# SBUF placement: spacer tiles between pools and a wider stride for the split-weight slots

A Trainium2 kernel in Tile, reviewed for correctness before it was run.

## The reference

~~~python
import jax, jax.numpy as jnp
from jax import lax
import numpy as np
D_MODEL = 1024
BATCH = 1
SEQ = 512
DEPTH = 1
MLSTM_HEADS = 4
MLSTM_HEAD_DIM = D_MODEL // 8
MLSTM_WIDTH = MLSTM_HEADS * MLSTM_HEAD_DIM
HGRN_HEADS = 4
HGRN_HEAD_DIM = D_MODEL // 8
HGRN_WIDTH = HGRN_HEADS * HGRN_HEAD_DIM
MIX_WIDTH = MLSTM_WIDTH + HGRN_WIDTH
CONV_WIDTH = 4
MLSTM_CHUNK = 64
HGRN_CHUNK = 16
D_FF = ((8 * D_MODEL // 3 + 255) // 256) * 256
FFN_RESIDUAL_WEIGHT = 0.5
EPS = 1e-6
N_MOD = 9
M_NEG = -1e30
PROJ_SPLITS = [MLSTM_WIDTH, MLSTM_WIDTH, MLSTM_WIDTH, MLSTM_WIDTH, 2 * MLSTM_HEADS,
               HGRN_WIDTH, HGRN_WIDTH, HGRN_WIDTH, HGRN_WIDTH]
PROJ_WIDTH = sum(PROJ_SPLITS)
PROJ_IDX = list(np.cumsum(PROJ_SPLITS)[:-1])
kernel_name = "hymba_mlstm_hgrn2_macaron_layer"
def rmsnorm(x, g):
    xf = x.astype(jnp.float32)
    y = xf * lax.rsqrt(jnp.mean(xf * xf, axis=-1, keepdims=True) + EPS)
    return (y * g.astype(jnp.float32)).astype(x.dtype)
def head_rmsnorm(h, g, n_heads):
    B, S, W = h.shape
    hf = h.astype(jnp.float32).reshape(B, S, n_heads, W // n_heads)
    hf = hf * lax.rsqrt(jnp.mean(hf * hf, axis=-1, keepdims=True) + EPS)
    return hf.reshape(B, S, W) * g.astype(jnp.float32)
def split_heads(a, n_heads):
    B, S, W = a.shape
    return a.reshape(B, S, n_heads, W // n_heads).transpose(0, 2, 1, 3)
def merge_heads(a):
    B, H, S, dh = a.shape
    return a.transpose(0, 2, 1, 3).reshape(B, S, H * dh)
def to_chunks(a, L):
    B, H, S = a.shape[:3]
    return jnp.moveaxis(a.reshape(B, H, S // L, L, *a.shape[3:]), 2, 0)
def from_chunks(a):
    nc, B, H, L, d = a.shape
    return jnp.moveaxis(a, 0, 2).reshape(B, H, nc * L, d)
def causal_dwconv(x, w, b):
    C = x.shape[-1]
    y = lax.conv_general_dilated(x, w.astype(x.dtype)[:, None, :], window_strides=(1,),
                                 padding=[(CONV_WIDTH - 1, 0)],
                                 dimension_numbers=('NWC', 'WIO', 'NWC'),
                                 feature_group_count=C)
    return y + b.astype(x.dtype)
def mlstm_chunkwise(q, k, v, log_i, log_f):
    B, H, S, dh = q.shape
    L = MLSTM_CHUNK
    causal = jnp.tril(jnp.ones((L, L), dtype=bool))
    xs = (to_chunks(q, L), to_chunks(k, L), to_chunks(v, L), to_chunks(log_i, L), to_chunks(log_f, L))
    def step(carry, inp):
        C, n, m = carry
        qb, kb, vb, li, lf = inp
        bcum = jnp.cumsum(lf, axis=-1)
        d = bcum[..., :, None] - bcum[..., None, :] + li[..., None, :]
        d = jnp.where(causal, d, -jnp.inf)
        inter = bcum + m[..., None]
        m_t = jnp.maximum(inter, jnp.max(d, axis=-1))
        w = jnp.exp(d - m_t[..., None])
        a = jnp.exp(inter - m_t)
        s = jnp.einsum('bhtd,bhsd->bhts', qb, kb) * w
        num = a[..., None] * jnp.einsum('bhtd,bhde->bhte', qb, C) + jnp.einsum('bhts,bhse->bhte', s, vb)
        den = a * jnp.einsum('bhtd,bhd->bht', qb, n) + jnp.sum(s, axis=-1)
        h = num / jnp.maximum(jnp.abs(den), jnp.exp(-m_t))[..., None]
        m_new = m_t[..., -1]
        g = jnp.exp(bcum[..., -1:] - bcum + li - m_new[..., None])
        decay = jnp.exp(bcum[..., -1] + m - m_new)
        C_new = decay[..., None, None] * C + jnp.einsum('bhs,bhsd,bhse->bhde', g, kb, vb)
        n_new = decay[..., None] * n + jnp.einsum('bhs,bhsd->bhd', g, kb)
        return (C_new, n_new, m_new), h
    init = (jnp.zeros((B, H, dh, dh), jnp.float32), jnp.zeros((B, H, dh), jnp.float32),
            jnp.full((B, H), M_NEG, jnp.float32))
    _, hs = lax.scan(step, init, xs)
    return from_chunks(hs)
def hgrn2_chunkwise(q, k, v, log_f):
    B, H, S, dk = q.shape
    dv = v.shape[-1]
    L = HGRN_CHUNK
    causal = jnp.tril(jnp.ones((L, L), dtype=bool))[:, :, None]
    xs = (to_chunks(q, L), to_chunks(k, L), to_chunks(v, L), to_chunks(log_f, L))
    def step(Sst, inp):
        qb, kb, vb, gb = inp
        bc = jnp.cumsum(gb, axis=2)
        inter = jnp.einsum('bhtc,bhce->bhte', qb * jnp.exp(bc), Sst)
        dec = jnp.exp(jnp.where(causal, bc[:, :, :, None, :] - bc[:, :, None, :, :], -jnp.inf))
        att = jnp.einsum('bhtc,bhsc,bhtsc->bhts', qb, kb, dec)
        o = inter + jnp.einsum('bhts,bhse->bhte', att, vb)
        S_new = jnp.exp(bc[:, :, -1])[..., None] * Sst + jnp.einsum(
            'bhsc,bhse->bhce', kb * jnp.exp(bc[:, :, -1:] - bc), vb)
        return S_new, o
    _, os = lax.scan(step, jnp.zeros((B, H, dk, dv), jnp.float32), xs)
    return from_chunks(os)
def swiglu(y, w_gate, w_up, w_down):
    return (jax.nn.silu(y @ w_gate) * (y @ w_up)) @ w_down
def token_mix(y, w_in, conv_w, conv_b, gate_b, mnorm_g, lb, hnorm_g, w_out):
    f32 = jnp.float32
    p = y @ w_in
    mq, mk, mv, mo, mif, hq, hf, hi, hg = jnp.split(p, PROJ_IDX, axis=-1)
    qk = jax.nn.silu(causal_dwconv(jnp.concatenate([mq, mk], axis=-1), conv_w, conv_b))
    mq, mk = jnp.split(qk, 2, axis=-1)
    q = split_heads(mq, MLSTM_HEADS).astype(f32)
    k = split_heads(mk, MLSTM_HEADS).astype(f32) * (MLSTM_HEAD_DIM ** -0.5)
    v = split_heads(mv, MLSTM_HEADS).astype(f32)
    gates = (mif.astype(f32) + gate_b.astype(f32)).transpose(0, 2, 1)
    log_i = gates[:, :MLSTM_HEADS]
    log_f = jax.nn.log_sigmoid(gates[:, MLSTM_HEADS:])
    hm = merge_heads(mlstm_chunkwise(q, k, v, log_i, log_f))
    out_m = head_rmsnorm(hm, mnorm_g, MLSTM_HEADS) * jax.nn.sigmoid(mo.astype(f32))
    fgate = lb.astype(f32) + (1.0 - lb.astype(f32)) * jax.nn.sigmoid(hf.astype(f32))
    hq_ = split_heads(jax.nn.silu(hq.astype(f32)), HGRN_HEADS)
    hk_ = split_heads(1.0 - fgate, HGRN_HEADS)
    hv_ = split_heads(hi.astype(f32), HGRN_HEADS)
    hlf = split_heads(jnp.log(fgate), HGRN_HEADS)
    ho = merge_heads(hgrn2_chunkwise(hq_, hk_, hv_, hlf))
    out_h = head_rmsnorm(ho, hnorm_g, HGRN_HEADS) * jax.nn.silu(hg.astype(f32))
    merged = jnp.concatenate([out_m, out_h], axis=-1).astype(y.dtype)
    return merged @ w_out
def setup_inputs(seed: int = 0) -> dict:
    key = jax.random.key(seed)
    ks = jax.random.split(key, 32)
    nrm = jax.random.normal
    D, F = D_MODEL, D_FF
    def gain(k, n):
        return 1.0 + 0.05 * nrm(k, (DEPTH, n), jnp.float32)
    forget_bias = jnp.linspace(3.0, 6.0, MLSTM_HEADS, dtype=jnp.float32)[None, :] \
        + 0.1 * nrm(ks[14], (DEPTH, MLSTM_HEADS), jnp.float32)
    input_bias = 0.1 * nrm(ks[15], (DEPTH, MLSTM_HEADS), jnp.float32)
    return {
        "x": nrm(ks[0], (BATCH, SEQ, D), jnp.float32),
        "c": nrm(ks[1], (BATCH, D), jnp.float32),
        "ada_w": 0.5 * (D ** -0.5) * nrm(ks[2], (DEPTH, D, N_MOD * D), jnp.float32),
        "ada_b": 0.02 * nrm(ks[3], (DEPTH, N_MOD * D), jnp.float32),
        "ffn1_pre_g": gain(ks[4], D),
        "ffn1_post_g": gain(ks[5], D),
        "ffn1_w_gate": (D ** -0.5) * nrm(ks[6], (DEPTH, D, F), jnp.float32),
        "ffn1_w_up": (D ** -0.5) * nrm(ks[7], (DEPTH, D, F), jnp.float32),
        "ffn1_w_down": (F ** -0.5) * nrm(ks[8], (DEPTH, F, D), jnp.float32),
        "mix_pre_g": gain(ks[9], D),
        "mix_post_g": gain(ks[10], D),
        "w_in": (D ** -0.5) * nrm(ks[11], (DEPTH, D, PROJ_WIDTH), jnp.float32),
        "mlstm_conv_w": (CONV_WIDTH ** -0.5) * nrm(ks[12], (DEPTH, CONV_WIDTH, 2 * MLSTM_WIDTH), jnp.float32),
        "mlstm_conv_b": 0.02 * nrm(ks[13], (DEPTH, 2 * MLSTM_WIDTH), jnp.float32),
        "mlstm_gate_b": jnp.concatenate([input_bias, forget_bias], axis=-1),
        "mlstm_norm_g": gain(ks[16], MLSTM_WIDTH),
        "hgrn_lb_logits": nrm(ks[17], (DEPTH + 1, HGRN_WIDTH), jnp.float32),
        "hgrn_norm_g": gain(ks[18], HGRN_WIDTH),
        "w_out": (MIX_WIDTH ** -0.5) * nrm(ks[19], (DEPTH, MIX_WIDTH, D), jnp.float32),
        "ffn2_pre_g": gain(ks[20], D),
        "ffn2_post_g": gain(ks[21], D),
        "ffn2_w_gate": (D ** -0.5) * nrm(ks[22], (DEPTH, D, F), jnp.float32),
        "ffn2_w_up": (D ** -0.5) * nrm(ks[23], (DEPTH, D, F), jnp.float32),
        "ffn2_w_down": (F ** -0.5) * nrm(ks[24], (DEPTH, F, D), jnp.float32),
    }
def reference(x, c, ada_w, ada_b, ffn1_pre_g, ffn1_post_g, ffn1_w_gate, ffn1_w_up, ffn1_w_down,
              mix_pre_g, mix_post_g, w_in, mlstm_conv_w, mlstm_conv_b, mlstm_gate_b, mlstm_norm_g,
              hgrn_lb_logits, hgrn_norm_g, w_out, ffn2_pre_g, ffn2_post_g, ffn2_w_gate, ffn2_w_up,
              ffn2_w_down):
    lb_all = jnp.cumsum(jax.nn.softmax(hgrn_lb_logits.astype(jnp.float32), axis=0), axis=0)
    sc = jax.nn.silu(c)
    h = x
    for l in range(DEPTH):
        mod = (sc @ ada_w[l] + ada_b[l])[:, None, :]
        (sh1, sc1, g1, sh2, sc2, g2, sh3, sc3, g3) = jnp.split(mod, N_MOD, axis=-1)
        y = rmsnorm(h, ffn1_pre_g[l]) * (1.0 + sc1) + sh1
        y = swiglu(y, ffn1_w_gate[l], ffn1_w_up[l], ffn1_w_down[l])
        h = h + FFN_RESIDUAL_WEIGHT * g1 * rmsnorm(y, ffn1_post_g[l])
        y = rmsnorm(h, mix_pre_g[l]) * (1.0 + sc2) + sh2
        y = token_mix(y, w_in[l], mlstm_conv_w[l], mlstm_conv_b[l], mlstm_gate_b[l], mlstm_norm_g[l],
                      lb_all[l], hgrn_norm_g[l], w_out[l])
        h = h + g2 * rmsnorm(y, mix_post_g[l])
        y = rmsnorm(h, ffn2_pre_g[l]) * (1.0 + sc3) + sh3
        y = swiglu(y, ffn2_w_gate[l], ffn2_w_up[l], ffn2_w_down[l])
        h = h + FFN_RESIDUAL_WEIGHT * g3 * rmsnorm(y, ffn2_post_g[l])
    return h
_drawn_inputs = setup_inputs
def setup_inputs(seed=0):
    import zlib
    import numpy as np
    out = dict(_drawn_inputs(seed))
    spreads = {}
    factors = {'ffn1_pre_g': 5.281,
     'ffn1_post_g': 7.062,
     'mix_pre_g': 3.129,
     'mix_post_g': 3.781,
     'mlstm_conv_b': 64.0,
     'mlstm_norm_g': 29.568,
     'hgrn_lb_logits': 2.881,
     'hgrn_norm_g': 5.207,
     'ffn2_pre_g': 5.844,
     'ffn2_post_g': 8.0}
    for name, (base, spread) in spreads.items():
        noise = np.random.default_rng([zlib.crc32(name.encode()), seed]).standard_normal(out[name].shape)
        drawn = base * np.exp(spread * noise) if base else spread * noise
        out[name] = __import__('jax').numpy.asarray(drawn.astype(out[name].dtype))
    for name, factor in factors.items():
        out[name] = (out[name] * factor).astype(out[name].dtype)
    return out
~~~

## The kernel before

This version passed the check below.

Parts that the change does not touch are left out, as marked.

~~~python
from contextlib import ExitStack
import concourse.bass as bass
import concourse.tile as tile
from concourse import mybir
from concourse._compat import with_exitstack
F32 = mybir.dt.float32
F32R = mybir.dt.float32r
U8 = mybir.dt.uint8
AF = mybir.ActivationFunctionType
ALU = mybir.AluOpType
AX = mybir.AxisListType
P = 128
T = 512
NT = T // P
D = 1024
KT = D // P
FF = 2816
NF = FF // P
NH = 4
EPS = 1e-6
START_F = 3
FF2_F = 3
@with_exitstack
def layer_kernel(ctx: ExitStack, tc: tile.TileContext, x, c, cols, gate_b,
                 ident_d, masks_d, causal_d, ada_w, wgu1, wd1, w_ft, w_vh, w_mv, w_out, wgu2, wd2, out):
    nc = tc.nc
    const = ctx.enter_context(tc.tile_pool(name="const", bufs=1))
    small = ctx.enter_context(tc.tile_pool(name="small", bufs=3))
    resid = ctx.enter_context(tc.tile_pool(name="resid", bufs=1))
    wraw = ctx.enter_context(tc.tile_pool(name="wraw", bufs=4))
    wsp = ctx.enter_context(tc.tile_pool(name="wsp", bufs=4))
    tmp = ctx.enter_context(tc.tile_pool(name="tmp", bufs=2))
    psum = ctx.enter_context(tc.tile_pool(name="psum", bufs=6, space=bass.MemoryType.PSUM))
    dram = ctx.enter_context(tc.tile_pool(name="dram", bufs=1, space=bass.MemoryType.DRAM))
    def mm_tile(name):
        return psum.tile([P, 512], F32, tag="mm", name=name)
    def tr_tile(name):
        return psum.tile([P, 512], F32, tag="tr", name=name, bufs=2)
    def tmp_tile(name):
        return tmp.tile([P, D], F32, tag="tmp", name=name)
    h = resid.tile([P, NT, D], F32, name="h")
    sc = const.tile([P, D], F32, name="sc")
    crow = small.tile([P, T], F32, tag="x2", name="crow")[0:2, :]
    nc.sync.dma_start(crow, c.rearrange("o (a b) -> (o a) b", a=2))
    for i in range(NT):
        nc.sync.dma_start(h[:, i, :], x[i * P:(i + 1) * P, :])
    col = const.tile([P, 176], F32, name="col")
    nc.scalar.dma_start(col, cols)
    ident = const.tile([P, P], F32, name="ident")
    nc.scalar.dma_start(ident, ident_d)
    mhalf = const.tile([P, NT], F32, name="mhalf")
    nc.gpsimd.memset(mhalf, -0.5)
    one = const.tile([P, 1], F32, name="one")
    nc.vector.memset(one, 1.0)
    sg = small.tile([P, T], F32, tag="x2", name="sg")[0:2, :]
    nc.scalar.activation(sg, crow, AF.Sigmoid)
    nc.vector.tensor_tensor(out=crow, in0=crow, in1=sg, op=ALU.mult)
    for q in range(2):
        pc = tr_tile(f"pc{q}")
        nc.tensor.matmul(pc, ident[0:2, q:q + 1].broadcast_to([2, P]), crow, start=True, stop=True)
        nc.vector.tensor_copy(sc[:, q * T:(q + 1) * T], pc)
    junk = small.tile([P, D], F32, tag="G", name="junk", bufs=1)
    bs1 = const.tile([P, 24], F32, name="bs1")
    nc.gpsimd.tensor_scalar(bs1, col[:, 24:48], 1.0, None, ALU.add)
    def unit(src, n, name, dst=None, park=None):
        if park is None:
            raw = wraw.tile([P, 1040], F32, tag="raw", name=f"r_{name}")[:, :n]
        else:
            raw = wsp.tile([P, 1040], F32, tag=park, name=f"r_{name}")[:, :n]
        nc.sync.dma_start(raw, src)
        if dst is None:
            hi = wsp.tile([P, 1040], F32R, tag="hi", name=f"h_{name}")[:, :n]
            lo = wsp.tile([P, 1040], F32R, tag="lo", name=f"l_{name}")[:, :n]
        else:
            hi, lo = dst
        nc.scalar.copy(hi, raw)
        nc.vector.tensor_tensor(out=lo, in0=raw, in1=hi.bitcast(F32), op=ALU.subtract)
        return hi, lo
    def mm3(ps, lhs, rhs, start, stop):
        nc.tensor.matmul(ps, lhs[0], rhs[0], start=start, stop=False)
        nc.tensor.matmul(ps, lhs[0], rhs[1], start=False, stop=False)
        nc.tensor.matmul(ps, lhs[1], rhs[0], start=False, stop=stop)
    modc = [const.tile([P, 3, KT], F32, name=f"modc{s}") for s in range(3)]
    def ada(s, kind, j):
        raw = wraw.tile([P, 1040], F32, tag="raw", name=f"a_{s}_{kind}_{j}")[:, :D]
        pieces = 2 if s + j == 0 and kind < 2 else 1
        for q in range(pieces):
            sl = slice(q * D // pieces, (q + 1) * D // pieces)
            nc.sync.dma_start(raw[:, sl], ada_w[(s * 3 + kind) * KT + j, :, sl])
        init = bs1[:, s * KT + j:s * KT + j + 1] if kind == 0 else col[:, 24 * (kind + 1) + s * KT + j:][:, 0:1]
        v = modc[s][:, kind, j:j + 1]
        parts = 4
        w = D // parts
        acc = v if parts == 1 else small.tile([P, 4], F32, tag="part", name=f"part{s}_{kind}_{j}")
        for q in range(parts):
            sl = slice(q * w, (q + 1) * w)
            nc.vector.tensor_tensor_reduce(out=raw[:, sl], in0=raw[:, sl], in1=sc[:, sl], scale=1.0,
                                           scalar=init if q == 0 else 0.0, op0=ALU.mult, op1=ALU.add,
                                           accum_out=acc[:, q:q + 1])
        if parts > 1:
            nc.vector.tensor_reduce(out=v, in_=acc[:, :parts], axis=AX.X, op=ALU.add)
    def ada_scale(s, j0=0, n=KT):
        v = modc[s][:, 0, j0:j0 + n]
        nc.vector.tensor_tensor(out=v, in0=v, in1=col[:, s * KT + j0:s * KT + j0 + n], op=ALU.mult)
    gates = {}
    def gate_rows(s):
        g = modc[s][:, 2, :]
        nc.vector.tensor_tensor(out=g, in0=g, in1=col[:, 152 + s * KT:152 + (s + 1) * KT], op=ALU.mult)
        nc.vector.tensor_scalar(g, g, (1.0 if s == 1 else 0.5) * float(D) ** 0.5, None, ALU.mult)
        gates[s] = dram.tile([1, D], F32, name=f"gd{s}")
        nc.sync.dma_start(gates[s].rearrange("o (j p) -> p (o j)", p=P), g)
    def gate_load(s):
        row, gates[s] = gates[s], small.tile([P, D], F32, tag="G", name=f"G{s}", bufs=1)
        nc.sync.dma_start(gates[s], row.broadcast_to([P, D]))
    def rstd_of(ss, n, w, name):
        r = small.tile([P, NT], F32, tag="rstd", name=name, bufs=6)[:, :w]
        nc.vector.tensor_scalar(r, ss, 1.0 / n, EPS, ALU.mult, ALU.add)
        nc.gpsimd.tensor_tensor(out=r, in0=r, in1=mhalf[:, :w], op=ALU.pow)
        return r
    def normed(i, s, halves=False):
        if halves:
            n = [small.tile([P, T], F32, tag="ysb", name=f"n{s}_{i}_{q}", bufs=4) for q in range(2)]
            t = junk
        else:
            t = tmp_tile(f"n{s}_{i}")
            n = [t[:, :T], t[:, T:]]
        ss = small.tile([P, 1], F32, tag="ss", name=f"ss{s}_{i}", bufs=6)
        nc.scalar.activation(t, h[:, i, :], AF.Square, accum_out=ss)
        r = small.tile([P, NT], F32, tag="rstd", name=f"rs{s}_{i}", bufs=6)[:, :1]
        nc.vector.tensor_scalar(r, ss, 1.0 / D, EPS, ALU.mult, ALU.add)
        nc.gpsimd.tensor_tensor(out=r, in0=r, in1=mhalf[:, :1], op=ALU.pow)
        if not halves:
            nc.vector.tensor_scalar(t, h[:, i, :], r, None, ALU.mult)
            return n
        for q in range(2):
            nc.scalar.activation(n[q], h[:, i, q * T:(q + 1) * T], AF.Copy, scale=r)
        return n
    ypool = ctx.enter_context(tc.tile_pool(name="ypool", bufs=1))
    def y_tiles(s):
        return (ypool.tile([P, KT, T], F32R, tag="yhi", name=f"yhi{s}"),
                ypool.tile([P, KT, T], F32R, tag="ylo", name=f"ylo{s}"))
    def y_token_tile(s, i, y, n):
        ts_ = slice(i * P, (i + 1) * P)
        for q in range(2):
            ps = tr_tile(f"pst{s}_{i}_{q}")
            pv = ps.rearrange("p (k t) -> p k t", k=4)
            for k4 in range(4):
                k = q * 4 + k4
                nc.tensor.transpose(pv[:, k4, :], n[q][:, k4 * P:(k4 + 1) * P], ident)
            yf = small.tile([P, T], F32, tag="x2", name=f"yf{s}_{i}_{q}").rearrange("p (a b) -> p a b", a=4)
            hv = y[0][:, q * 4:q * 4 + 4, ts_]
            for k4 in range(4):
                k = q * 4 + k4
                if q == 0:
                    nc.scalar.activation(yf[:, k4, :], pv[:, k4, :], AF.Identity,
                                         bias=modc[s][:, 1, k:k + 1], scale=modc[s][:, 0, k:k + 1])
                else:
                    nc.vector.tensor_scalar(yf[:, k4, :], pv[:, k4, :], modc[s][:, 0, k:k + 1],
                                            modc[s][:, 1, k:k + 1], ALU.mult, ALU.add)
            if q == 0:
                nc.vector.tensor_copy(hv, yf)
            else:
                nc.scalar.copy(hv, yf)
            nc.vector.tensor_tensor(out=y[1][:, q * 4:q * 4 + 4, ts_], in0=yf, in1=hv.bitcast(F32),
                                    op=ALU.subtract)
    def swiglu_evac(f, psg, psu, hT, tag):
        t = small.tile([P, T], F32, tag="x2", name=f"t{tag}_{f}")
        nc.scalar.activation(t, psg, AF.Sigmoid)
        nc.vector.tensor_tensor(out=t, in0=t, in1=psg, op=ALU.mult)
        nc.vector.tensor_tensor(out=t, in0=t, in1=psu, op=ALU.mult)
        nc.scalar.copy(hT[0][:, f, :], t)
        nc.vector.tensor_tensor(out=hT[1][:, f, :], in0=t, in1=hT[0][:, f, :].bitcast(F32), op=ALU.subtract)
    def k3(u):
        return tuple(v.rearrange("p (k n) -> p k n", k=KT) for v in u)
    def up_tile(f, wgu, y, hT, tag):
        us = [k3(unit(wgu[f, g], 1024, f"{tag}_{f}_{g}")) for g in range(2)]
        ps = [mm_tile(f"pu{tag}_{f}_{g}") for g in range(2)]
        for g in range(2):
            for k in range(KT):
                mm3(ps[g], (us[g][0][:, k, :], us[g][1][:, k, :]), (y[0][:, k, :], y[1][:, k, :]),
                    k == 0, k == KT - 1)
        swiglu_evac(f, ps[0], ps[1], hT, tag)
    def down(wd, hT, tag, s, nxt, n=NF, order=lambda f: f, pump=None, drain=None, rest=()):
        t0, ss0, later = [], [], []
        nu = n // 2
        for half in range(2):
            acc = [mm_tile(f"pd{tag}_{half}_{i}") for i in range(NT)]
            def step(u, i, v):
                for e in range(2):
                    f = order(2 * u + e)
                    mm3(acc[i], (hT[0][:, f, i * P:(i + 1) * P], hT[1][:, f, i * P:(i + 1) * P]),
                        (v[0][:, e, :], v[1][:, e, :]), u == 0 and e == 0, u == nu - 1 and e == 1)
            last = []
            for u in range(nu):
                v = unit(wd[half, u], 1024, f"d{tag}_{half}_{u}")
                v = tuple(a.rearrange("p (e n) -> p e n", e=2) for a in v)
                if rest:
                    rest.pop(0)()
                if u < nu - 4 or (drain and half == 0):
                    if drain and u == nu - 1:
                        drain()
                    for i in range(NT):
                        step(u, i, v)
                        if pump:
                            pump()
                else:
                    last.append((u, v))
            for i in range(NT):
                for n_, (u, v) in enumerate(last):
                    step(u, i, v)
                    if n_ == 0 and len(later) > 1:
                        later.pop(0)()
                if half == 0:
                    yt = small.tile([P, T], F32, tag="ysb", name=f"ysb{tag}_{i}", bufs=4)
                    ss = small.tile([P, 1], F32, tag="ssa", name=f"ssa{tag}_{i}", bufs=4)
                    nc.scalar.activation(yt, acc[i], AF.Square, accum_out=ss)
                    nc.vector.tensor_tensor(out=yt, in0=acc[i], in1=gates[s][:, 0:T], op=ALU.mult)
                    t0.append(yt)
                    ss0.append(ss)
                    continue
                post(tag, s, i, t0[i], acc[i], ss0[i], nxt is None)
                if nxt is not None:
                    nn = normed(i, nxt[0])
                    later.append(lambda i=i, nn=nn: y_token_tile(nxt[0], i, nxt[1], nn))
        return later
    def post(tag, s, i, t0, ps, ss0, final):
        ss1 = small.tile([P, 1], F32, tag="ss", name=f"ssb{tag}_{i}", bufs=6)
        t1 = small.tile([P, T], F32, tag="x2", name=f"t1{tag}_{i}")
        nc.scalar.activation(t1, ps, AF.Square, accum_out=ss1)
        r = small.tile([P, NT], F32, tag="rstd", name=f"rp{tag}_{i}", bufs=6)[:, :1]
        nc.vector.tensor_scalar(r, ss1, ss0, D * EPS, ALU.add, ALU.add)
        nc.gpsimd.tensor_tensor(out=r, in0=r, in1=mhalf[:, :1], op=ALU.pow)
        nc.vector.tensor_tensor(out=t1, in0=ps, in1=gates[s][:, T:D], op=ALU.mult)
        for q, t in enumerate((t0, t1)):
            hv = h[:, i, q * T:(q + 1) * T]
            nc.vector.scalar_tensor_tensor(out=hv, in0=t, scalar=r, in1=hv, op0=ALU.mult, op1=ALU.add)
            if final:
                nc.sync.dma_start(out[i * P:(i + 1) * P, q * T:(q + 1) * T], hv)
    def ffn1():
        with tc.tile_pool(name="hT1", bufs=1) as hp:
            hT = (hp.tile([P, NF, T], F32R, name="hThi1"), hp.tile([P, NF, T], F32R, name="hTlo1"))
            y = y_tiles(0)
            ns = [normed(i, 0, i >= 2) for i in range(NT)]
            dst, ps = [], []
            for v in range(2 * START_F):
                sl = slice(NF - 2 * (v + 1), NF - 2 * v)
                dst.append(tuple(a[:, sl, :].rearrange("p a b -> p (a b)") for a in hT))
            def prep(k):
                ada(0, 0, k)
                ada(0, 1, k)
                ada_scale(0, k, 1)
                pt = tr_tile(f"pts{k}")
                for i in range(NT):
                    nc.tensor.transpose(pt[:, i * P:(i + 1) * P], ns[i][k // 4][:, k % 4 * P:(k % 4 + 1) * P], ident)
                sca, shi = modc[0][:, 0, k:k + 1], modc[0][:, 1, k:k + 1]
                nc.scalar.activation(y[0][:, k, :], pt, AF.Identity, bias=shi, scale=sca)
                yf = small.tile([P, T], F32, tag="x2", name=f"yfs{k}")
                nc.scalar.activation(yf, pt, AF.Identity, bias=shi, scale=sca)
                nc.vector.tensor_tensor(out=y[1][:, k, :], in0=yf, in1=y[0][:, k, :].bitcast(F32), op=ALU.subtract)
            us = [k3(d) for d in dst]
            def first(v, k):
                if k == 0:
                    ps.append(mm_tile(f"ps_s{v}"))
                mm3(ps[v], (us[v][0][:, k, :], us[v][1][:, k, :]), (y[0][:, k, :], y[1][:, k, :]),
                    k == 0, k == KT - 1)
            def load(v, half):
                sl = slice(half * 512, (half + 1) * 512)
                unit(wgu1[v // 2, v % 2, :, sl], 512, f"s{v}_{half}", tuple(d[:, sl] for d in dst[v]),
                     park=("hi", "lo")[v % 2])
            nv = 2 * START_F
            prep(0)
            for v in range(3):
                load(v, 0)
            prep(1)
            for v in range(3):
                first(v, 0)
            for v in range(3, nv):
                load(v, 0)
            for v in range(3):
                first(v, 1)
            prep(2)
            for v in range(3, nv):
                first(v, 0)
                first(v, 1)
            prep(3)
            for v in range(3):
                load(v, 1)
            for v in range(nv):
                first(v, 2)
            prep(4)
            for v in range(3, nv):
                load(v, 1)
            for v in range(nv):
                first(v, 3)
            for k in range(4, KT):
                for v in range(nv):
                    first(v, k)
# ... lines 298 to 316 left out
    def mix(y, later):
        with ExitStack() as mc:
            mp = mc.enter_context(tc.tile_pool(name="mixp", bufs=1))
            def x2(name):
                return mp.tile([P, T], F32, tag="m2", name=name, bufs=9)
            def x2s(name):
                return small.tile([P, T], F32, tag="x2", name=name)
            def gate_tile(name):
                return small.tile([P, T], F32, tag="ysb", name=name, bufs=4)
            masks = mp.tile([P, KT, P], U8, name="masks")
# ... lines 327 to 329 left out
            causal = mp.tile([P, P], F32, name="causal")
            nc.sync.dma_start(causal, causal_d)
            gbias = mp.tile([P, 8], F32, name="gbias")
            nc.sync.dma_start(gbias, gate_b[0:1, :].broadcast_to([P, 8]))
            l0, l1 = col[:, 136:140], col[:, 140:144]
            lbt = mp.tile([P, 3, NH], F32, name="lbt")
# ... lines 336 to 341 left out
            lb = mp.tile([P, 2, NH], F32, name="lb")
# ... lines 343 to 365 left out
            vh = mp.tile([P, NT, T], F32, name="vh")
# ... lines 367 to 370 left out
                    u = us[k // 2]
                    mm3(ps, yk(k, i), (u[0][:, k % 2, :], u[1][:, k % 2, :]), k == 0, k == KT - 1)
                    if later and k == 1:
                        later.pop(0)()
                nc.scalar.copy(vh[:, i, :], ps)
            va = mp.tile([P, NT, NH, P + 1], F32, name="va")
            nc.gpsimd.memset(va[:, :, :, P:P + 1], 1.0)
            gat = mp.tile([P, NT, 8], F32, name="gat")
            mus = [tuple(a.rearrange("p (k n) -> p k n", k=2) for a in unit(w_mv[u], 1040, f"mv{u}")) for u in range(4)]
            for i in range(NT):
                psa, psb = mm_tile(f"pmva{i}"), mm_tile(f"pmvb{i}")
                for k in range(KT):
                    u = mus[k // 2]
                    mm3(psa[:, :256], yk(k, i), tuple(a[:, k % 2, 0:256] for a in u), k == 0, k == KT - 1)
                for k in range(KT):
                    u = mus[k // 2]
                    mm3(psb[:, :264], yk(k, i), tuple(a[:, k % 2, 256:520] for a in u), k == 0, k == KT - 1)
                nc.scalar.copy(va[:, i, 0:2, 0:P], psa[:, :256].rearrange("p (a b) -> p a b", a=2))
                nc.scalar.copy(va[:, i, 2:4, 0:P], psb[:, :256].rearrange("p (a b) -> p a b", a=2))
                nc.vector.tensor_tensor(out=gat[:, i, :], in0=psb[:, 256:264], in1=gbias, op=ALU.add)
            rowb = x2("rowb")[:NH, :]
            rowv = x2("rowv")[:NH, :]
            rowm = x2("rowm")[:NH, :]
            negm = x2("negm")[:NH, :]
            negm_d = dram.tile([NH, T], F32, name="negm_d")
            o4 = one[:NH, 0:1].broadcast_to([NH, T])
            lg = mp.tile([P, 2, NT, NH], F32, name="lg")
            vcol = mp.tile([P, 2, NT, NH], F32, name="vcol")
            def gates_a():
                fx = gat[:, :, 4:8]
                nc.scalar.activation(lg[:, 0], fx, AF.Abs)
                nc.scalar.activation(lg[:, 0], lg[:, 0], AF.Exp, scale=-1.0)
                nc.scalar.activation(lg[:, 1], lg[:, 0], AF.Ln, bias=1.0)
                nc.vector.scalar_tensor_tensor(out=lg[:, 0], in0=fx, scalar=0.0, in1=lg[:, 1], op0=ALU.min,
                                               op1=ALU.subtract)
            def gates_b():
                pli, plf = tr_tile("pli"), tr_tile("plf")
                for i in range(NT):
                    nc.tensor.transpose(pli[:NH, i * P:(i + 1) * P], gat[:, i, 0:4], ident)
                    nc.tensor.transpose(plf[:NH, i * P:(i + 1) * P], lg[:, 0, i, :], ident)
                nc.vector.tensor_tensor_scan(rowb, o4, plf[:NH, :], 0.0, ALU.mult, ALU.add)
                nc.vector.tensor_tensor(out=rowv, in0=pli[:NH, :], in1=rowb, op=ALU.subtract)
                nc.vector.tensor_tensor_scan(rowm, o4, rowv, -1e30, ALU.mult, ALU.max)
                nc.vector.tensor_scalar(negm, rowm, -1.0, None, ALU.mult)
                nc.sync.dma_start(negm_d, negm)
                nc.vector.tensor_tensor(out=rowb, in0=rowb, in1=rowm, op=ALU.add)
            def gates_c():
                pvm = tr_tile("pvm")
                pvv = pvm[:, :32].rearrange("p (a i n) -> p a i n", a=2, i=NT)
                for i in range(NT):
                    nc.tensor.transpose(pvv[:, 0, i, :], rowv[:, i * P:(i + 1) * P], ident[:NH, :NH])
                    nc.tensor.transpose(pvv[:, 1, i, :], rowb[:, i * P:(i + 1) * P], ident[:NH, :NH])
                nc.vector.tensor_copy(vcol[:, 0], pvv[:, 0])
                nc.scalar.activation(vcol[:, 1], pvv[:, 1], AF.Exp, scale=-1.0)
            gates_a()
            chains[1] += [lambda: None, gates_b, lambda: None, gates_c, lambda: None]
            mhi = mp.tile([P, KT, T], F32R, name="mhi")
            mlo = mp.tile([P, KT, T], F32R, name="mlo")
            def merge(c, o, gate):
                pt = tr_tile(f"pmt{c}")
                for i in range(NT):
                    nc.tensor.transpose(pt[:, i * P:(i + 1) * P], o[:, i * P:(i + 1) * P], ident)
                t = x2s(f"mt{c}")
                nc.vector.scalar_tensor_tensor(out=t, in0=pt, scalar=col[:, 144 + c:145 + c], in1=gate,
                                               op0=ALU.mult, op1=ALU.mult)
                nc.scalar.copy(mhi[:, c, :], t)
                nc.vector.tensor_tensor(out=mlo[:, c, :], in0=t, in1=mhi[:, c, :].bitcast(F32), op=ALU.subtract)
            def transposed(name, k):
                ps = tr_tile(f"pkt{name}")
                for j in range(NT - 1):
                    nc.tensor.transpose(ps[:, j * P:(j + 1) * P], k[:, j * P:(j + 1) * P], ident)
                kt = mp.tile([P, NT - 1, P], F32, tag="kt", name=f"kt{name}", bufs=2)
                return ps[:, :(NT - 1) * P].rearrange("p (a b) -> p a b", b=P), kt
            def states(S, pv, decay):
                nc.scalar.copy(S[:, 0, :], pv[:, 0, :])
                for j in range(1, NT - 1):
                    nc.vector.scalar_tensor_tensor(out=S[:, j, :], in0=S[:, j - 1, :], scalar=decay[:, j:j + 1],
                                                   in1=pv[:, j, :], op0=ALU.mult, op1=ALU.add)
            def hgrn_head(hd):
                s = {}
                def evac_f(ps):
                    f1, kk = s["f1"], s["kk"] = x2(f"f1_{hd}"), x2(f"kk{hd}")
                    nc.scalar.activation(kk, ps, AF.Sigmoid)
                    nc.vector.tensor_scalar(f1, kk, lb[:, 1, hd:hd + 1], lb[:, 0, hd:hd + 1], ALU.mult, ALU.add)
                    nc.vector.tensor_scalar(kk, f1, -1.0, 1.0, ALU.mult, ALU.add)
                def evac_q(ps):
                    qq = s["qq"] = x2(f"qq{hd}")
                    nc.scalar.activation(qq, ps, AF.Sigmoid)
                    nc.vector.tensor_tensor(out=qq, in0=qq, in1=ps, op=ALU.mult)
                    s["A"] = mp.tile([P, NT, P], F32, tag="A", name=f"A{hd}", bufs=2)
                    nc.gpsimd.memset(s["A"], 0.0)
                    s["tb"] = x2(f"tb{hd}")
                def evac_g(ps):
                    g = s["g"] = gate_tile(f"gh{hd}")
                    nc.scalar.activation(g, ps, AF.Sigmoid)
                    nc.vector.tensor_tensor(out=g, in0=g, in1=ps, op=ALU.mult)
                def intra(lev):
                    kk, qq = s["kk"], s["qq"]
                    ps = mm_tile(f"pl{hd}_{lev}")
                    pv = ps.rearrange("p (i t) -> p i t", i=NT)
                    for i in range(NT):
                        sl = slice(i * P, (i + 1) * P)
                        nc.tensor.matmul(pv[:, i, :], kk[:, sl], qq[:, sl], start=True, stop=True)
                    return lambda: nc.vector.copy_predicated(
                        s["A"], masks[:, lev:lev + 1, :].broadcast_to([P, NT, P]), pv)
                def raise_level(b, t):
                    n2 = T // (2 * b)
                    tv = t.rearrange("p (n two) -> p n two", two=2)
                    qv = s["qq"].rearrange("p (n two b) -> p n two b", two=2, b=b)
                    kv = s["kk"].rearrange("p (n two b) -> p n two b", two=2, b=b)
                    tl = tv[:, :, 0:1].broadcast_to([P, n2, b])
                    tr = tv[:, :, 1:2].broadcast_to([P, n2, b])
                    nc.vector.tensor_tensor(out=qv[:, :, 1, :], in0=qv[:, :, 1, :], in1=tl, op=ALU.mult)
# ... lines 484 to 503 left out
                def state():
                    ps = mm_tile(f"pu{hd}")
                    S = s["S"] = mp.tile([P, NT - 1, P + 1], F32, tag="S", name=f"Sh{hd}", bufs=2)[:, :, :P]
# ... lines 507 to 511 left out
                def values():
# ... lines 513 to 521 left out
                    ss = small.tile([P, NT], F32, tag="ss4", name=f"ssh{hd}", bufs=4)
# ... lines 523 to 533 left out
            def mlstm_head(hd):
# ... lines 535 to 550 left out
                def load_m():
                    s["m"] = mp.tile([P, T], F32, tag="negm", name=f"m{hd}", bufs=2)
                    nc.sync.dma_start(s["m"], negm_d[hd:hd + 1, :].broadcast_to([P, T]))
                def weights():
                    E = s["E"] = mp.tile([P, 7 * P + 8], F32, tag="E", name=f"E{hd}", bufs=2)
# ... lines 556 to 561 left out
                    mx = small.tile([P, NT], F32, tag="mx", name=f"mx{hd}", bufs=2)[:, :NT - 1]
# ... lines 563 to 571 left out
                def scores():
# ... lines 573 to 577 left out
                    E = s["E"]
# ... lines 579 to 585 left out
                def state():
                    ps = mm_tile(f"pun{hd}")
                    S = s["S"] = mp.tile([P, NT - 1, P + 1], F32, tag="S", name=f"Sm{hd}", bufs=2)
# ... lines 589 to 592 left out
                def values(b):
# ... lines 594 to 596 left out
                    ss = small.tile([P, 2], F32, tag="ss4", name=f"ssm{hd}_{b}", bufs=4)
                    dn = small.tile([P, 2], F32, tag="dn", name=f"dn{hd}_{b}", bufs=2)
# ... lines 599 to 605 left out
                                             start=False, stop=True)
                    nc.scalar.activation(ov, pv[:, :, 0:P], AF.Square)
                    nc.vector.tensor_copy(dn, pv[:, :, P])
                    nc.vector.scalar_tensor_tensor(out=dn, in0=dn, scalar=-1.0, in1=dn, op0=ALU.mult, op1=ALU.max)
                    nc.vector.tensor_tensor(out=dn, in0=dn, in1=vcol[:, 1, 2 * b:2 * b + 2, hd], op=ALU.max)
                    nc.vector.reciprocal(dn, dn)
                    nc.vector.tensor_reduce(out=ss, in_=ov, axis=AX.X, op=ALU.add)
                    nc.vector.tensor_tensor(out=ss, in0=ss, in1=dn, op=ALU.mult)
                    nc.vector.tensor_tensor(out=ss, in0=ss, in1=dn, op=ALU.mult)
                    r = rstd_of(ss, P, 2, f"rm{hd}_{b}")
                    nc.vector.tensor_tensor(out=r, in0=r, in1=dn, op=ALU.mult)
                    nc.vector.tensor_tensor(out=ov, in0=pv[:, :, 0:P], in1=r.unsqueeze(2).broadcast_to([P, 2, P]),
                                            op=ALU.mult)
                def queue():
                    chains[1].extend([weights, scores, state] + [lambda b=b: values(b) for b in range(2)])
                def finish():
                    chains[1].extend([lambda: None] * 2 + [lambda: merge(hd, s["o"], s["g"])])
                return (lambda ps: evac_conv(hd, ps)), (lambda ps: evac_conv(NH + hd, ps)), evac_g, queue, finish, load_m
            H = [hgrn_head(hd) for hd in range(NH)]
            M = [mlstm_head(hd) for hd in range(NH)]
            def h_qf(hd):
                proj_feat(hd, H[hd][0])
                proj_feat(4 + hd, H[hd][1])
                H[hd][3]()
            def h_g(hd):
                proj_feat(16 + hd, H[hd][2])
                H[hd][4]()
            def m_qk(hd):
                M[hd][5]()
                proj_feat(8 + hd, M[hd][0])
                proj_feat(12 + hd, M[hd][1])
                M[hd][3]()
            def m_g(hd):
                proj_feat(20 + hd, M[hd][2])
                M[hd][4]()
            rest = [lambda j=j: ada(1, 2, j) for j in range(KT)] + [lambda: gate_rows(1), lambda: None, lambda: gate_load(1)]
            h_qf(0)
            for hd in range(NH):
                m_qk(hd)
                rest.pop(0)()
                h_g(hd)
                m_g(hd)
                rest.pop(0)()
                if hd + 1 < NH:
                    h_qf(hd + 1)
            last = rest.pop()
            while rest:
                rest.pop(0)()
            rest = [lambda: None, last]
            def order(f):
                return f // 2 + NH * (f % 2)
            y3 = y_tiles(2)
            later = down(w_out, (mhi, mlo), "m", 1, (2, y3), n=KT, order=order, pump=pump, drain=drain, rest=rest)
        return y3, later
    def ffn2(y, later):
        with tc.tile_pool(name="hT2", bufs=1) as hp:
            hT = (hp.tile([P, NF, T], F32R, name="hThi2"), hp.tile([P, NF, T], F32R, name="hTlo2"))
            us = []
            for f in range(FF2_F):
                us.append([])
                for g in range(2):
                    dst = None
                    if f == FF2_F - 1:
                        sl = slice(NF - 2 * (g + 1), NF - 2 * g)
                        dst = tuple(a[:, sl, :].rearrange("p a b -> p (a b)") for a in hT)
                    us[f].append(k3(unit(wgu2[f, g], 1024, f"b_{f}_{g}", dst)))
            ps = []
            for hf in range(2):
                sl = slice(hf * 256, (hf + 1) * 256)
                for f in range(FF2_F):
                    if hf == 0:
                        ps.append([mm_tile(f"pub_{f}_{g}") for g in range(2)])
                    for g in range(2):
                        for k in range(KT):
                            mm3(ps[f][g][:, sl], (us[f][g][0][:, k, :], us[f][g][1][:, k, :]),
                                (y[0][:, k, sl], y[1][:, k, sl]), k == 0, k == KT - 1)
                            if later and k == 3 and f == g:
                                later.pop(0)()
                    if hf == 1:
                        swiglu_evac(f, ps[f][0], ps[f][1], hT, "b")
            rest = [lambda j=j: ada(2, 2, j) for j in range(KT)] + [lambda: gate_rows(2), lambda: None, lambda: gate_load(2)]
            for f in range(FF2_F, NF):
                up_tile(f, wgu2, y, hT, "b")
                if rest:
                    rest.pop(0)()
            down(wd2, hT, "b", 2, None)
    ffn2(*mix(*ffn1()))
def kernel(x, c, ada_w, ada_b, ffn1_pre_g, ffn1_post_g, ffn1_w_gate, ffn1_w_up, ffn1_w_down,
           mix_pre_g, mix_post_g, w_in, mlstm_conv_w, mlstm_conv_b, mlstm_gate_b, mlstm_norm_g,
           hgrn_lb_logits, hgrn_norm_g, w_out, ffn2_pre_g, ffn2_post_g, ffn2_w_gate, ffn2_w_up,
           ffn2_w_down):
    import numpy as np
    import concourse.bacc as bacc
    from concourse.bass_utils import run_bass_kernel_spmd
    def a(v):
        return np.asarray(v)
    def columns(v):
        return a(v).reshape(-1, P).T
    def up(w_gate, w_up):
        w = np.stack([a(w_gate)[0], a(w_up)[0]])
        return w.reshape(2, KT, P, NF, P).transpose(3, 0, 2, 1, 4).reshape(NF, 2, P, KT * P)
    def dn(w):
        return a(w)[0].reshape(NF // 2, 2, P, 2, T).transpose(3, 0, 2, 1, 4).reshape(2, NF // 2, P, 2 * T)
    w = a(w_in)[0]
    starts = np.cumsum([0, 512, 512, 512, 512, 8, 512, 512, 512])
    mq, mk, mv, mo, mif, hq, hf, hi, hg = np.split(w, starts[1:], axis=1)
    def feat(m):
        return m.reshape(KT, P, NH, P).transpose(2, 1, 0, 3).reshape(NH, P, KT * P)
    def tok(m):
        n = m.shape[1]
        return m.reshape(KT // 2, 2, P, n).transpose(0, 2, 1, 3).reshape(KT // 2, P, 2 * n)
    ab = a(ada_b)[0].reshape(9, D)
    cols = np.concatenate(
# ... lines 719 to 733 left out
    ins = {
# ... lines 735 to 739 left out
        "w_ft": np.concatenate([feat(m) for m in (hf, hq, mq, mk, hg, mo)]),
        "w_vh": tok(hi), "w_mv": tok(np.concatenate([mv, mif], axis=1)), "w_out": wo,
        "wgu2": up(ffn2_w_gate, ffn2_w_up), "wd2": dn(ffn2_w_down),
    }
    nc = bacc.Bacc("TRN2", target_bir_lowering=False, num_devices=1, dynamic_dma_scratch_size=1024)
    arrays, args = {}, []
    for name, v in ins.items():
        v = np.ascontiguousarray(v)
        arrays[f"in_{name}_dram"] = v
        args.append(nc.dram_tensor(f"in_{name}_dram", v.shape, mybir.dt.from_np(v.dtype), kind="ExternalInput").ap())
    args.append(nc.dram_tensor("out_0_dram", (T, D), F32, kind="ExternalOutput").ap())
# ... lines 751 to 755 left out
~~~

## The change

The change adjusts where the large SBUF buffers start without touching the computation. A helper `phase` reserves small spacer tiles ahead of the weight pools, the `y` tiles, the FFN hidden tiles and the merged mixer output. Their sizes come from `GAP_W`, `GAP_Y`, `GAP_H` and `GAP_M`. The slots of `wsp` grow from 1040 to 1088 floats so that consecutive `hi` and `lo` slots sit at a different stride.

~~~diff
--- before.py
+++ after.py
@@ -18,21 +18,30 @@
 NF = FF // P
 NH = 4
 EPS = 1e-6
 START_F = 3
+GAP_W = 160
+GAP_Y = 64
+GAP_H = 128
+GAP_M = 64
 FF2_F = 3
 @with_exitstack
 def layer_kernel(ctx: ExitStack, tc: tile.TileContext, x, c, cols, gate_b,
                  ident_d, masks_d, causal_d, ada_w, wgu1, wd1, w_ft, w_vh, w_mv, w_out, wgu2, wd2, out):
     nc = tc.nc
     const = ctx.enter_context(tc.tile_pool(name="const", bufs=1))
     small = ctx.enter_context(tc.tile_pool(name="small", bufs=3))
     resid = ctx.enter_context(tc.tile_pool(name="resid", bufs=1))
+    gap = ctx.enter_context(tc.tile_pool(name="gap", bufs=1))
     wraw = ctx.enter_context(tc.tile_pool(name="wraw", bufs=4))
     wsp = ctx.enter_context(tc.tile_pool(name="wsp", bufs=4))
     tmp = ctx.enter_context(tc.tile_pool(name="tmp", bufs=2))
     psum = ctx.enter_context(tc.tile_pool(name="psum", bufs=6, space=bass.MemoryType.PSUM))
     dram = ctx.enter_context(tc.tile_pool(name="dram", bufs=1, space=bass.MemoryType.DRAM))
+    def phase(pool, name, nbytes):
+        if nbytes:
+            pool.tile([P, nbytes // 4], F32, name=name)
+    phase(gap, "gap_w", GAP_W)
     def mm_tile(name):
         return psum.tile([P, 512], F32, tag="mm", name=name)
     def tr_tile(name):
         return psum.tile([P, 512], F32, tag="tr", name=name, bufs=2)
@@ -65,13 +74,13 @@
     def unit(src, n, name, dst=None, park=None):
         if park is None:
             raw = wraw.tile([P, 1040], F32, tag="raw", name=f"r_{name}")[:, :n]
         else:
-            raw = wsp.tile([P, 1040], F32, tag=park, name=f"r_{name}")[:, :n]
+            raw = wsp.tile([P, 1088], F32, tag=park, name=f"r_{name}")[:, :n]
         nc.sync.dma_start(raw, src)
         if dst is None:
-            hi = wsp.tile([P, 1040], F32R, tag="hi", name=f"h_{name}")[:, :n]
-            lo = wsp.tile([P, 1040], F32R, tag="lo", name=f"l_{name}")[:, :n]
+            hi = wsp.tile([P, 1088], F32R, tag="hi", name=f"h_{name}")[:, :n]
+            lo = wsp.tile([P, 1088], F32R, tag="lo", name=f"l_{name}")[:, :n]
         else:
             hi, lo = dst
         nc.scalar.copy(hi, raw)
         nc.vector.tensor_tensor(out=lo, in0=raw, in1=hi.bitcast(F32), op=ALU.subtract)
@@ -135,8 +144,9 @@
         for q in range(2):
             nc.scalar.activation(n[q], h[:, i, q * T:(q + 1) * T], AF.Copy, scale=r)
         return n
     ypool = ctx.enter_context(tc.tile_pool(name="ypool", bufs=1))
+    phase(ypool, "gap_y", GAP_Y)
     def y_tiles(s):
         return (ypool.tile([P, KT, T], F32R, tag="yhi", name=f"yhi{s}"),
                 ypool.tile([P, KT, T], F32R, tag="ylo", name=f"ylo{s}"))
     def y_token_tile(s, i, y, n):
@@ -237,8 +247,9 @@
             if final:
                 nc.sync.dma_start(out[i * P:(i + 1) * P, q * T:(q + 1) * T], hv)
     def ffn1():
         with tc.tile_pool(name="hT1", bufs=1) as hp:
+            phase(hp, "gap_h1", GAP_H)
             hT = (hp.tile([P, NF, T], F32R, name="hThi1"), hp.tile([P, NF, T], F32R, name="hTlo1"))
             y = y_tiles(0)
             ns = [normed(i, 0, i >= 2) for i in range(NT)]
             dst, ps = [], []
@@ -423,8 +434,9 @@
                 nc.vector.tensor_copy(vcol[:, 0], pvv[:, 0])
                 nc.scalar.activation(vcol[:, 1], pvv[:, 1], AF.Exp, scale=-1.0)
             gates_a()
             chains[1] += [lambda: None, gates_b, lambda: None, gates_c, lambda: None]
+            phase(mp, "gap_m", GAP_M)
             mhi = mp.tile([P, KT, T], F32R, name="mhi")
             mlo = mp.tile([P, KT, T], F32R, name="mlo")
             def merge(c, o, gate):
                 pt = tr_tile(f"pmt{c}")
@@ -658,8 +670,9 @@
             later = down(w_out, (mhi, mlo), "m", 1, (2, y3), n=KT, order=order, pump=pump, drain=drain, rest=rest)
         return y3, later
     def ffn2(y, later):
         with tc.tile_pool(name="hT2", bufs=1) as hp:
+            phase(hp, "gap_h2", GAP_H)
             hT = (hp.tile([P, NF, T], F32R, name="hThi2"), hp.tile([P, NF, T], F32R, name="hTlo2"))
             us = []
             for f in range(FF2_F):
                 us.append([])
~~~

## The check

The check is the build for the chip, then a run in the instruction-level simulator with its race detector on. The run must end, and the outputs must be finite and agree with the reference within bounds. The ways it can end:

A. it passes
B. a data race: two accesses to the same memory (SBUF, PSUM or DRAM) that nothing orders, a PSUM bank conflict among them
C. a semaphore race: a wait that different increments can meet, or an increment or clear that is not ordered with a wait and can change what the wait sees
D. deadlock or hang: instructions wait on each other for ever, whether the build finds the cycle, the simulator stops, or the run times out
E. NaN or inf turns up in an output or on the way
F. wrong values: finite, but they differ from the reference by more than the check allows
G. a read of memory that was never written or still holds another tile's data, or an access out of bounds
H. the build refuses the kernel: no space, an operand or instruction that the hardware rules do not allow, or a check of the builder such as low-precision accumulation
I. the chip stops the program with an error

## The review, before the run

No instruction is added, removed or reordered by the diff. Only allocations change, so the risks are space, slot bookkeeping, and code that depends on a tile's width or address.

**Space, pools that stay open.** All sizes are bytes per partition, with small tiles rounded to 32.
- `const` is about 5760 and `small` about 19296. The latter has `x2` 6144, `ysb` 8192, `G` 4096 and small columns.
- `h` is 16384, `wraw` 16640, `tmp` 8192, and `yhi` plus `ylo` 32768.
- `wsp` was 8 × 4160 = 33280 and becomes 8 × 4352 = 34816, which is 1536 more.
- `gap_w` adds 160 and `gap_y` adds 64.
- The total goes from about 132320 to about 134080.

**Space, FFN phases.** `hThi` and `hTlo` take 2 × 45056 = 90112, and `gap_h1` or `gap_h2` adds 128. The peak is about 224320.

**Space, mixer.**
- `m2` is 9 × 2048 = 18432, `mhi` and `mlo` are 32768, and `vh` and `va` are 16448.
- `E` is 7232, `A` 4096, `negm` 4096, `kt` 3072 and `S` about 3136.
- Masks and small tiles bring the pool to roughly 91330, and `gap_m` adds 64. The peak is about 225470.

The Trainium skill's SBUF page gives 224 KiB active, which is 229376. The build passes `dynamic_dma_scratch_size=1024` instead of keeping a 16 KiB carveout. The old version already needed more than 208 KiB and built, so the smaller scratch is in effect. About 228350 is left, so roughly 2.8 KiB stays free in the worst phase. Tiles in lines not shown would have to exceed that to break the build. The helpers there mostly draw from the counted tags `m2`, `x2` and `ysb`.

**Spacer tiles.** `pool.tile([P, nbytes // 4], F32, name=name)` is called with its result dropped. Nothing writes or reads the tile.
- No uninitialised read can arise from it.
- A slot is taken at first write, so a spacer never competes for one. Each spacer has its own name, and therefore its own tag, in a `bufs=1` pool.
- Its release has no accessors to wait for, so it adds no edge to a cycle.
- The remaining doubt is whether the builder rejects a tile with no access.
- `name` is given explicitly, so no variable name is needed for the tag. `gates[s] = dram.tile([1, D], F32, name=f"gd{s}")` already relies on that.

**Widened slots.** Every 1088-wide tile is cut at once by `[:, :n]` with n at most 1040. `rearrange("p (k n) -> p k n", k=KT)` therefore still sees 1024 columns, and `w_mv` still sees 1040. The `park` form, which borrows tags `hi` and `lo`, was widened too, so sizes within a tag agree. `wraw` is unchanged and shares no tag with `wsp`. Slot counts stay at four per tag.

**Alignment.** The gaps are 160, 64, 128 and 64 bytes, and the slot grows by 192. All are multiples of 32. The Trainium skill's SBUF page asks only for a start at a multiple of the element size. No start partition changes, so no Vector quadrant pairing changes.

**Ordering.** Tile derives dependencies from tile accesses, and these are the same as before. Reuse of the `hT1` region by `mixp` and then `hT2` still follows pool exit and tile releases. A spacer inside that region has no accessor that could be missed. DMA semaphores are generated as before.

**PSUM.** `mm` (6) plus `tr` (2) still fill eight banks, and accumulation flags are untouched.

**Numerics.** Operands, operation order and dtypes are identical, so the values should match the passing version.

**Scope.** `phase` is defined before its first call and is closed over by `ffn1`, `mix` and `ffn2`. `mp`, `hp` and `ypool` exist where they are used.

The place that deserves the least trust is the untouched tile created in `phase`, followed by the space margin in `mix`.

A 83%, B 2%, C 1%, D 3%, E 1%, F 2%, G 1%, H 6%, I 1%

Forecast: A

## The result

The version passed the check. It also gave the right result on a Trainium2 chip.

## Why

The change alters allocations only, and its new demands fit. The run was in order in the simulator, and the chip gave the right result.

**Space.** This was the second doubt that the review named. Counted from the printed tiles, 32-byte rounding included, the open pools go from about 132320 to 134080 bytes per partition.
- The FFN phases add 90112 for `hThi` and `hTlo` and 128 for the spacer, which makes about 224320.
- The mixer adds about 91330 and a 64-byte spacer, which makes about 225470.
- With `dynamic_dma_scratch_size=1024`, read as bytes per partition, about 228350 of the 229376 bytes remain for tiles. The tightest phase therefore keeps roughly 2.8 KiB.

The slack is small. The widening is paid eight times, because tags `hi` and `lo` have four slots each. By the same count, slots of 1200 floats instead of 1088 would cost 5120 bytes more than the old ones. The mixer would then need about 229060 bytes and would not fit. That variant was not run.

**The wider slots.** Each of the three changed lines still ends in `[:, :n]`, for example `hi = wsp.tile([P, 1088], F32R, tag="hi", name=f"h_{name}")[:, :n]`. The DMA, `nc.scalar.copy(hi, raw)` and the subtraction therefore see n columns as before. `k3` still divides 1024 columns by 8 into blocks of 128. Without the cut, `hi` would have 1088 columns against 1024 in `raw`, and `k3` would cut blocks of 136. The added columns are never written, so they hold the simulator's NaN fill. These slips were not run.

**Slots and waiting.** `bufs` is unchanged for `wsp`, so there are still four `hi` and four `lo` slots. The parked raw tiles use the same two tags as before, so the change gives slot reuse no new waiter. Each spacer has its own name and hence its own tag, and no instruction writes or reads it. It cannot hold a slot that another tile needs.

**The untouched tile.** `pool.tile([P, nbytes // 4], F32, name=name)` drops its result. The passing build shows that a tile without any access is accepted. Since nothing reads it, its unwritten bytes cannot reach an output.

**Reuse of memory between phases.** `hT1`, `mixp` and `hT2` open one after another and may cover the same bytes at shifted offsets. The printed code carries no hand-written semaphores or addresses there. Tile derives the waits from tile accesses and releases, so a shifted start brings its own dependencies. The race detector reported nothing.

**Numbers.** Operands, dtypes, `start` and `stop` flags and the traced order of operations are the same as in the earlier passing version. The PSUM pool is untouched, with six `mm` and two `tr` tiles.

**What the evidence does not settle.** No address map is printed, so it is not shown that the spacers really move the tiles behind them. The scheduled instruction order is not shown either, nor the builder's own figure for free space. Some mixer lines are left out, so that sum rests on the visible tiles. Nothing shows whether the new placement changes the run time.

## On a chip

A simulator pass leaves open whether real engine and DMA timing would expose an ordering that the race detector did not model; here the run on a Trainium2 chip also gave the right result, which rests on the reported result alone. That the roughly 225 KB peak lies inside backed memory rests on the count from the code and on the 224 KiB active size in the Trainium skill's "SBUF — State Buffer" page.

## The review in hindsight

The forecast was right. The step that decided it was the byte count of both peak phases against the space left after the 1024-byte scratch, together with the remark that every 1088-wide tile "is cut at once by `[:, :n]`". From printed lines, these closed the shape question and narrowed the space question, which still depended on lines not shown.

The doubt it kept, "whether the builder rejects a tile with no access", could not be closed from the code. The build answered it.

One statement was broader than the code supports: "No instruction is added, removed or reordered by the diff." This holds for the traced order. Tile may reorder ready work, and whether its schedule stayed the same was not checked. The argument did not need that, since dependencies are derived from tile accesses in any case.

## What to carry to other kernels

When a change only moves or pads buffers, add up bytes per partition for every set of pools open together, and multiply a wider slot by its slot count and by its number of tags. Then check that each user of a widened tile still cuts it to the columns it fills before a DMA, a copy or a `rearrange`. A spacer tile that nothing writes or reads was accepted by the build here and cannot feed unwritten bytes into a result.
